# First-pass evacuation of the gathered expert inputs from PSUM, divided between the Activation and Vector engines by bank

A Trainium2 kernel in raw Bass, reviewed for correctness before it was run.

## The reference

~~~python
import jax, jax.numpy as jnp
from jax import lax
import numpy as np
D_MODEL = 1024
BATCH = 1
SEQ = 256
DEPTH = 1
DEC_BATCH = 8
DEC_SEQ = 1
PAST_LEN = 2048
PAGE_SIZE = 128
D_CONV = D_MODEL // 2
CONV_GROUPS = 4
CONV_WIDTH = 3
D_REC = D_MODEL // 2
N_REC_HEADS = 4
HEAD_K = D_REC // N_REC_HEADS
HEAD_V = D_REC // N_REC_HEADS
D_MIX = D_CONV + D_REC
CHUNK = 64
N_META = 16
N_EXPERTS = 32
TOP_K = 4
D_FF = D_MODEL
SWIGLU_LIMIT = 7.0
SWIGLU_ALPHA = 1.702
EPS = 1e-5
SPLIT_SIZES = (D_CONV, D_CONV, D_CONV, D_REC, D_REC, D_REC, D_REC)
SPLIT_POINTS = tuple(int(p) for p in np.cumsum(SPLIT_SIZES)[:-1])
D_IN = sum(SPLIT_SIZES)
kernel_name = "hymba_conv_hgrn2_moe_step"
def _rmsnorm(x, g):
    xf = x.astype(jnp.float32)
    out = xf * lax.rsqrt(jnp.mean(xf * xf, axis=-1, keepdims=True) + EPS)
    return (out * g.astype(jnp.float32)).astype(x.dtype)
def _gla_chunk(S0, q, k, v, logf):
    b = jnp.cumsum(logf.astype(jnp.float32), axis=2)
    C = q.shape[2]
    causal = jnp.tril(jnp.ones((C, C), dtype=bool))
    diff = b[:, :, :, None, :] - b[:, :, None, :, :]
    decay = jnp.exp(jnp.where(causal[:, :, None], diff, -jnp.inf))
    scores = jnp.einsum('bhtk,bhsk,bhtsk->bhts', q, k, decay)
    o = (jnp.einsum('bhts,bhsv->bhtv', scores, v)
         + jnp.einsum('bhtk,bhkv->bhtv', q * jnp.exp(b), S0))
    b_last = b[:, :, -1:, :]
    S_new = (jnp.exp(b_last[:, :, 0, :])[..., None] * S0
             + jnp.einsum('bhsk,bhsv->bhkv', k * jnp.exp(b_last - b), v))
    return S_new.astype(S0.dtype), o.astype(q.dtype)
def _gla_scan(S0, q, k, v, logf, chunk):
    Bn, H, T, _ = q.shape
    n = T // chunk
    def split(a):
        return jnp.moveaxis(a.reshape(Bn, H, n, chunk, a.shape[-1]), 2, 0)
    def step(S, xs):
        return _gla_chunk(S, *xs)
    S, o = lax.scan(step, S0, (split(q), split(k), split(v), split(logf)))
    return S, jnp.moveaxis(o, 0, 2).reshape(Bn, H, T, -1)
def _token_mixers(u, conv_buf, S0, conv_w, lb, rec_gain, segments):
    Bn, T, _ = u.shape
    bg, cg, hv, q, fx, iv, og = jnp.split(u, SPLIT_POINTS, axis=-1)
    bx = bg * hv
    xp = jnp.concatenate([conv_buf.astype(bx.dtype), bx], axis=1)
    conv = sum(conv_w[j] * xp[:, j:j + T] for j in range(CONV_WIDTH))
    y_conv = cg * conv
    new_buf = xp[:, T:]
    f = lb.astype(u.dtype) + (1 - lb.astype(u.dtype)) * jax.nn.sigmoid(fx)
    logf = jnp.log(f)
    kk = 1 - f
    def heads(a, d):
        return a.reshape(Bn, T, N_REC_HEADS, d).transpose(0, 2, 1, 3)
    qh, kh, vh, lfh = heads(q, HEAD_K), heads(kk, HEAD_K), heads(iv, HEAD_V), heads(logf, HEAD_K)
    S = S0
    outs = []
    start = 0
    for length, chunk in segments:
        sl = slice(start, start + length)
        S, o = _gla_scan(S, qh[:, :, sl], kh[:, :, sl], vh[:, :, sl], lfh[:, :, sl], chunk)
        outs.append(o)
        start += length
    o = jnp.concatenate(outs, axis=2)
    of = o.astype(jnp.float32)
    o = (of * lax.rsqrt(jnp.mean(of * of, axis=-1, keepdims=True) + EPS)).astype(u.dtype)
    o = o.transpose(0, 2, 1, 3).reshape(Bn, T, D_REC)
    y_rec = o * rec_gain * jax.nn.silu(og)
    return jnp.concatenate([y_conv, y_rec], axis=-1), new_buf, S
def _moe(x, router_w, router_b, w1, b1, w2, b2):
    logits = x.astype(jnp.float32) @ router_w.astype(jnp.float32) + router_b.astype(jnp.float32)
    top_logits, top_idx = lax.top_k(logits, TOP_K)
    gates = jax.nn.softmax(top_logits, axis=-1)
    combine = jnp.einsum('tk,tke->te', gates,
                         jax.nn.one_hot(top_idx, N_EXPERTS, dtype=jnp.float32)).astype(x.dtype)
    out = jnp.zeros_like(x)
    for e in range(N_EXPERTS):
        a = x @ w1[e] + b1[e]
        glu = jnp.minimum(a[:, ::2], SWIGLU_LIMIT)
        lin = jnp.clip(a[:, 1::2], -SWIGLU_LIMIT, SWIGLU_LIMIT)
        act = glu * jax.nn.sigmoid(SWIGLU_ALPHA * glu) * (lin + 1)
        out = out + combine[:, e:e + 1] * (act @ w2[e] + b2[e])
    return out
def setup_inputs(seed: int = 0) -> dict:
    key = jax.random.key(seed)
    ks = jax.random.split(key, 20)
    f32 = jnp.float32
    nrm = lambda k, shape, s: jax.random.normal(k, shape, f32) * s
    return {
        "x_prompt": nrm(ks[0], (BATCH, SEQ, D_MODEL), 1.0),
        "x_sample": nrm(ks[1], (DEC_BATCH, DEC_SEQ, D_MODEL), 1.0),
        "state_conv": nrm(ks[2], (DEPTH, DEC_BATCH, CONV_WIDTH - 1, D_CONV), 1.0),
        "state_rec": nrm(ks[3], (DEPTH, DEC_BATCH, N_REC_HEADS, HEAD_K, HEAD_V), 0.5),
        "meta_tokens": nrm(ks[4], (N_META, D_MODEL), 1.0),
        "norm_mix": 1.0 + nrm(ks[5], (DEPTH, D_MODEL), 0.02),
        "w_in": nrm(ks[6], (DEPTH, D_MODEL, D_IN), D_MODEL ** -0.5),
        "conv_w": nrm(ks[7], (DEPTH, CONV_WIDTH, D_CONV), CONV_WIDTH ** -0.5),
        "rec_lower_bound": nrm(ks[8], (DEPTH + 1, D_REC), 0.1),
        "rec_norm": 1.0 + nrm(ks[9], (DEPTH, D_REC), 0.02),
        "w_out": nrm(ks[10], (DEPTH, D_MIX, D_MODEL), D_MIX ** -0.5),
        "norm_ffn": 1.0 + nrm(ks[11], (DEPTH, D_MODEL), 0.02),
        "router_w": nrm(ks[12], (DEPTH, D_MODEL, N_EXPERTS), D_MODEL ** -0.5),
        "router_b": nrm(ks[13], (DEPTH, N_EXPERTS), 0.01),
        "expert_w1": nrm(ks[14], (DEPTH, N_EXPERTS, D_MODEL, 2 * D_FF), D_MODEL ** -0.5),
        "expert_b1": nrm(ks[15], (DEPTH, N_EXPERTS, 2 * D_FF), 0.01),
        "expert_w2": nrm(ks[16], (DEPTH, N_EXPERTS, D_FF, D_MODEL), D_FF ** -0.5),
        "expert_b2": nrm(ks[17], (DEPTH, N_EXPERTS, D_MODEL), 0.01),
        "norm_final": 1.0 + nrm(ks[18], (D_MODEL,), 0.02),
    }
def reference(x_prompt, x_sample, state_conv, state_rec, meta_tokens, norm_mix, w_in,
              conv_w, rec_lower_bound, rec_norm, w_out, norm_ffn, router_w, router_b,
              expert_w1, expert_b1, expert_w2, expert_b2, norm_final):
    Bp = x_prompt.shape[0]
    meta = jnp.broadcast_to(meta_tokens.astype(x_prompt.dtype), (Bp, N_META, D_MODEL))
    h_p = jnp.concatenate([meta, x_prompt], axis=1)
    h_s = x_sample
    lb_all = jnp.cumsum(jax.nn.softmax(rec_lower_bound.astype(jnp.float32), axis=0), axis=0)
    conv_p_l, rec_p_l, conv_s_l, rec_s_l = [], [], [], []
    for l in range(DEPTH):
        Lp = h_p.shape[1]
        Bs, Ls = h_s.shape[0], h_s.shape[1]
        n_p = Bp * Lp
        tok = jnp.concatenate([h_p.reshape(-1, D_MODEL), h_s.reshape(-1, D_MODEL)], axis=0)
        u = _rmsnorm(tok, norm_mix[l]) @ w_in[l]
        u_p = u[:n_p].reshape(Bp, Lp, D_IN)
        u_s = u[n_p:].reshape(Bs, Ls, D_IN)
        zero_buf = jnp.zeros((Bp, CONV_WIDTH - 1, D_CONV), u.dtype)
        zero_S = jnp.zeros((Bp, N_REC_HEADS, HEAD_K, HEAD_V), u.dtype)
        y_p, cb_p, S_p = _token_mixers(u_p, zero_buf, zero_S, conv_w[l], lb_all[l], rec_norm[l],
                                       ((N_META, N_META), (Lp - N_META, CHUNK)))
        y_s, cb_s, S_s = _token_mixers(u_s, state_conv[l], state_rec[l], conv_w[l], lb_all[l],
                                       rec_norm[l], ((Ls, Ls),))
        conv_p_l.append(cb_p)
        rec_p_l.append(S_p)
        conv_s_l.append(cb_s)
        rec_s_l.append(S_s)
        mix = jnp.concatenate([y_p.reshape(-1, D_MIX), y_s.reshape(-1, D_MIX)], axis=0) @ w_out[l]
        h_p = h_p + mix[:n_p].reshape(Bp, Lp, D_MODEL)
        h_s = h_s + mix[n_p:].reshape(Bs, Ls, D_MODEL)
        if l == DEPTH - 1:
            h_p = h_p[:, N_META:]
        n_p = h_p.shape[0] * h_p.shape[1]
        tok = jnp.concatenate([h_p.reshape(-1, D_MODEL), h_s.reshape(-1, D_MODEL)], axis=0)
        ff = _moe(_rmsnorm(tok, norm_ffn[l]), router_w[l], router_b[l],
                  expert_w1[l], expert_b1[l], expert_w2[l], expert_b2[l])
        h_p = h_p + ff[:n_p].reshape(h_p.shape)
        h_s = h_s + ff[n_p:].reshape(h_s.shape)
    y_prompt = _rmsnorm(h_p, norm_final)
    y_sample = _rmsnorm(h_s, norm_final)
    new_conv_prompt = jnp.stack(conv_p_l, axis=0)
    new_rec_prompt = jnp.stack(rec_p_l, axis=0)
    new_conv_sample = jnp.stack(conv_s_l, axis=0)
    new_rec_sample = jnp.stack(rec_s_l, axis=0)
    return (y_prompt, y_sample, new_conv_prompt, new_rec_prompt, new_conv_sample, new_rec_sample)
_drawn_inputs = setup_inputs
def setup_inputs(seed=0):
    import zlib
    import numpy as np
    out = dict(_drawn_inputs(seed))
    spreads = {}
    factors = {'rec_norm': 2.934,
     'expert_b1': 8.0,
     'expert_b2': 8.0,
     'norm_final': 8.447,
     'router_b': 3.802}
    for name, (base, spread) in spreads.items():
        noise = np.random.default_rng([zlib.crc32(name.encode()), seed]).standard_normal(out[name].shape)
        drawn = base * np.exp(spread * noise) if base else spread * noise
        out[name] = __import__('jax').numpy.asarray(drawn.astype(out[name].dtype))
    for name, factor in factors.items():
        out[name] = (out[name] * factor).astype(out[name].dtype)
    return out
~~~

## The kernel before

This version failed with a data race:

~~~text
PsumBankConflict: PSUM bank conflict (core 0): Activation READ(ps) and the earlier DVE READ(ps) both use PSUM bank 6, partitions 0-31, and nothing orders them: the earlier instruction is DVE instruction #222 and engine Activation is only synchronized with DVE instructions through #219. Two engines may not access one 2048-byte PSUM bank within the same 32-partition quadrant at the same time, reads included and whether or not their bytes overlap (here partitions 0-127 on DVE and 0-127 on Activation): the bank is one single-ported RAM per partition and the hardware does not arbitrate. On trn2 the NEFF runs to completion and NRT reports TRAINIUM_NC_ERROR_TYPE_PSUM_COLLISION (NRT_EXEC_COMPLETED_WITH_ERR, code 1004), a colliding read can return corrupted data and a colliding Activation or DVE write is mostly dropped; measured for every pairing of a PE write, an Activation read or write and a DVE read or write in one block, clean across quadrants and across banks. Order the two with a semaphore wait, or put them on different banks. (neuron-cc's scheduler fences such pairs, in a pass concourse does not run; Tile serializes the accesses to each PSUM bank.)
[cut]
~~~

Parts that the change does not touch are left out, as marked.

~~~python
import concourse.bass as bass
from concourse import mybir
from contextlib import ExitStack
F32 = mybir.dt.float32
BF16 = mybir.dt.bfloat16
U32 = mybir.dt.uint32
I32 = mybir.dt.int32
ALU = mybir.AluOpType
ACT = mybir.ActivationFunctionType
AX = mybir.AxisListType
P = 128
D = 1024
KT = D // P
HALF = D // 2
NS, NM, NP = 8, 16, 256
S0C, P0C = 0, NS + NM
TOK = NS + NM + NP
NT = NP + NS
HEADS = 4
E = 32
TOPK = 4
CAP = 64
PASSES = -(-NT // CAP)
PAIRS = E // 2
SLOTS = 8
LOADS = 12
LEVELS = 7
EPS = 1e-5
LIMIT = 7.0
ALPHA = 1.702
BG, CG, HV, QG, FX, IV, OG = range(7)
ORDER = [2, 0, 1]
TILE_COL = [P0C, P0C + P, 0]
TILE_ROWS = [P, P, NS + NM]
WIDE = [4 * P, 4 * P, P]
def bcast(ap, shape):
    return ap.to_broadcast(shape)
def build_step(nc, x_prompt, x_sample, state_conv, state_rec, meta_tokens, norm_mix, w_in, conv_w,
# ... lines 39 to 42 left out
    with ctx:
        def sem(name):
            return ctx.enter_context(nc.semaphore(name))
        ring = ctx.enter_context(nc.sbuf_tensor("ring", [P, SLOTS, 4096], F32))
        ARENA = 23508
        mem = ctx.enter_context(nc.sbuf_tensor("mem", [P, ARENA], F32))
# ... lines 49 to 106 left out
        decay_all = small[:, 80:88]
        gffn_q = small[:, 118:126]
        hssq_left, hbias = small[:, 126:127], small[:, 127:128]
        hi = ring[:, 6, :]
# ... lines 111 to 133 left out
        H_AT = [0, P + NS, P]
# ... lines 135 to 166 left out
        late = from_(lb2, HALF, 512)
        xgT4 = from_(xT, 2 * D).rearrange("p (k t s) -> p k t s", k=2, t=KT)
        glu, sig, lin = [from_(vtok, D, D * n) for n in range(3)]
        actT3 = cut(sig, P)
# ... lines 171 to 175 left out
        ps = ctx.enter_context(nc.psum_tensor("ps", [P, 8, 512], F32))
# ... lines 177 to 213 left out
        logit_ps, gate_sub, gate_exp, member_sb, pos_ps, count_ps, combT_ps, combT_sb = [
            sem(n) for n in ("logit_ps", "gate_sub", "gate_exp", "member_sb", "pos_ps",
                             "count_ps", "combT_ps", "combT_sb")]
        comb_sb, max_sb, oh0_sb, xgT0_dve = [sem(n) for n in ("comb_sb", "max_sb", "oh0_sb", "xgT0_dve")]
        pos_moved, oh_sb, ohg_sb, xgT_ps, xgT_sb, ohgT_ps, ohgT_sb, b1_sb = [
            sem(n) for n in ("pos_moved", "oh_sb", "ohg_sb", "xgT_ps", "xgT_sb", "ohgT_ps", "ohgT_sb",
                             "b1_sb")]
        a_ps, w_used, glu_sb, sig_sb, lin_sb, gl_sb, act_sb, actT_ps, actT_sb, y_sb = [
# ... lines 222 to 225 left out
        STEPS = [(c, l) for c in range(2) for l in range(LEVELS + 1)]
        PIECES = []
# ... lines 228 to 237 left out
        PROJ = [(g, j) for j in range(4) for g in (BG, HV)] + [(CG, j) for j in range(4)]
        SCHEDULE = []
        for n, proj in enumerate(PROJ):
            SCHEDULE.append(("proj", proj))
            SCHEDULE += PIECES[4 * n:4 * n + 4]
        SCHEDULE += PIECES[4 * len(PROJ):]
        SCORES = [p for p in PIECES if p[0] in ("diag", "score")]
        def score_no(s):
# ... lines 246 to 353 left out
        def _(pool):
# ... lines 355 to 364 left out
            pool.memset(eps_col, EPS)
            pool.dma_start(gffn_q.rearrange("p (u a) -> p u a", a=2),
                           norm_ffn[0].rearrange("(u q a) -> q u a", a=2, q=P)).then_inc(gffn_in, 16)
            keep(ident, ALU.not_equal, 0, 1, [[-1, P]], 1.0).then_inc(ident_sb, 1)
# ... lines 369 to 374 left out
            link(keep(cut(suffix_s, 32), ALU.is_ge, NS + NM - 1, -1, [[32, HEADS], [0, 32]]))
            halves = []
            for l in range(LEVELS):
                h = 1 << l
                nb = P // (2 * h)
                sp_l = spans3[:, l].rearrange("p (m a i) -> p m a i", a=2, i=h)
                bl_l = blocks3[:, l].rearrange("p (m a i) -> p m a i", a=2, i=h)
                halves.append((h, nb, sp_l, bl_l))
            for h, nb, sp_l, bl_l in halves:
                keep(sp_l[:, :, 1], ALU.is_ge, -h, 1, [[-2 * h, nb], [0, h]])
                keep(sp_l[:, :, 0], ALU.is_ge, -1, 1, [[-2 * h, nb], [-1, h]])
                keep(bl_l[:, :, 1], ALU.is_ge, 0, 1, [[-2 * h, nb], [0, h]])
                last = pool.memset(bl_l[:, :, 0], 0.0)
            link(last)
            for h, nb, sp_l, bl_l in halves:
                keep(sp_l[:, :, 1], ALU.is_ge, h, -1, [[2 * h, nb], [1, h]])
                keep(sp_l[:, :, 0], ALU.is_ge, h - 1, -1, [[2 * h, nb], [0, h]])
# ... lines 392 to 422 left out
            pool.dma_start(new_conv_sample[0].rearrange("b i n -> (b i) n"), ncrow[2:2 + 2 * NS, :])\
                .then_inc(conv_out, 16)
            pool.wait_ge(score_sb, len(SCORES))
            pool.memset(route[:, 0:480], 0.0)
            pool.memset(member_b3[:, 2], 0.0)
# ... lines 428 to 442 left out
            pool.wait_ge(hrec_sb, 1)
            link(pool.tensor_scalar(in_unit(rest3[0:NS, 2]), by_unit(h3[0:NS, 2]), hrstd[0:NS, 2:3], None, ALU.mult))
            pool.wait_ge(hi_sb, 1)
            pool.tensor_tensor(rest3[0:NS, 2], rest3[0:NS, 2], hi_s, ALU.subtract).then_inc(pool_parts, 1)
# ... lines 447 to 451 left out
        def _(act):
# ... lines 453 to 522 left out
                    if tails > 2:
                        act.wait_ge(khat_sb, tails - 2)
                    act.activation(tail3[:, tails % 2, 0:WIDE[a]], ps[:, 4, 0:WIDE[a]], ACT.Exp)\
                        .then_inc(tail_exp, 1)
            for c in range(2):
                act.wait_ge(o_ps, c + 1)
                act.activation(ex3[:, c], ps[:, c, :], ACT.Square).then_inc(osq_sb, 1)
            act.wait_ge(os_sb, 1)
            act.activation(tail3[:, 0, 0:P], oS, ACT.Square, accum_out=ossq[:, 8:9]).then_inc(osq_sb, 1)
            act.wait_ge(oss_sb, 2)
            act.wait_ge(osq_sb, 3)
            act.activation(orstd, ossq, ACT.Sqrt, bias=eps_col, scale=1.0 / P).then_inc(osq_sb, 1)
            act.wait_ge(mix_ps, 1)
            for g in range(1, 4):
                act.activation(hs_parts[g - 1], ps[32 * g:32 * g + NS, 2, :], ACT.Copy).then_inc(hs_sb, 1)
            def root_of(nth, i, bias):
                r = [P, P, NS][i]
                act.activation(hrstd[0:r, i:i + 1], hssq[0:r, i:i + 1], ACT.Sqrt, bias=bias[0:r],
                               scale=1.0 / D).then_inc(hrstd_act, 1)
            act.wait_ge(h_sb, 1)
            act.activation(rest3[0:NS, 2], h3[0:NS, 2], ACT.Square, accum_out=hssq[0:NS, 2:3]).then_inc(h_sq, 1)
            act.wait_ge(h_sq, 1)
            root_of(1, 2, eps_col)
            act.wait_ge(hT_ps, 1)
            act.activation(hT3[:, :, P:P + NS], ps[:, 3, 0:KT * NS].rearrange("p (t b) -> p t b", t=KT), ACT.Copy)\
                .then_inc(hT_act, 1)
            act.wait_ge(b1_sb, 1)
            act.wait_ge(hrec_sb, 1)
            act.activation(in_unit(hn_hi_mid_lo[2][0:NS, 0, :]), by_unit(h3[0:NS, 2]), ACT.Copy,
                           scale=hrstd[0:NS, 2:3]).then_inc(hi_sb, 1)
            act.wait_ge(h_sb, 3)
            act.activation(rest3[:, 0], h3[:, 0], ACT.Square, accum_out=hssq[:, 0:1]).then_inc(h_sq, 1)
            act.wait_ge(h_sq, 2)
            root_of(2, 0, eps_col)
            act.wait_ge(pool_parts, 1)
            act.activation(hn_hi_mid_lo[2][0:NS, 1, :], rest3[0:NS, 2], ACT.Copy).then_inc(mid_sb, 1)
            act.wait_ge(hrec_sb, 2)
            act.activation(in_unit(hn_hi_mid_lo[0][:, 0, :]), by_unit(h3[:, 0]), ACT.Copy,
                           scale=hrstd[:, 0:1]).then_inc(hi_sb, 1)
            act.wait_ge(hT_ps, 2)
            act.activation(hT3[:, 0:4, 0:P], ps[:, 0, :].rearrange("p (t b) -> p t b", t=4), ACT.Copy).then_inc(hT_act, 1)
            act.wait_ge(h_sb, 4)
            act.activation(rest3[:, 1, 0:HALF], h3[:, 1, 0:HALF], ACT.Square, accum_out=hssq_left).then_inc(h_sq, 1)
            act.wait_ge(rest_sb, 1)
            act.activation(hn_hi_mid_lo[0][:, 1, :], rest3[:, 0], ACT.Copy).then_inc(mid_sb, 1)
            act.wait_ge(logitT_ps, 1)
            act.activation(logitT[:, 0:P + NS], ps[:, 2, 0:P + NS], ACT.Copy).then_inc(hT_act, 1)
            act.wait_ge(hT_ps, 3)
            act.activation(hT3[:, 0:4, P + NS:NT], ps[:, 6, :].rearrange("p (t b) -> p t b", t=4), ACT.Copy)\
                .then_inc(hT_act, 1)
            act.wait_ge(h_sb, 5)
            act.activation(rest3[:, 1, HALF:D], h3[:, 1, HALF:D], ACT.Square, accum_out=hssq[:, 1:2]).then_inc(h_sq, 1)
            act.wait_ge(h_sq, 4)
            act.wait_ge(hrec_sb, 3)
            root_of(3, 1, hbias)
            act.wait_ge(hrec_sb, 4)
            for half in range(2):
                at = slice(half * HALF, (half + 1) * HALF)
                act.activation(hn_hi_mid_lo[1][:, 0, at], h3[:, 1, half:D:2], ACT.Copy,
                               scale=hrstd[:, 1:2]).then_inc(hi_sb, 1)
            for half in range(2):
                at = slice(half * HALF, (half + 1) * HALF)
                act.wait_ge(rest_sb, 2 + half)
                act.activation(hn_hi_mid_lo[1][:, 1, at], rest3[:, 1, at], ACT.Copy).then_inc(mid_sb, 1)
            def copy_xgT(n, k, share=4):
                for half in range(2):
                    act.wait_ge(xgT_ps, n * 2 + half + 1)
                    for q in range(share):
                        last = act.activation(xgT4[:, k, 4 * half + q], ps[:, 6 + half, q * P:(q + 1) * P], ACT.Copy,
                                              scale=gffn_q[:, 4 * half + q:4 * half + q + 1])
                    last.then_inc(xgT_sb, 1)
            def pair(c, i, k, last):
                n = num(c, i, k)
                for half in range(2):
                    act.wait_ge(glu_sb, n * 2 + half + 1)
                    at = slice(half * HALF, (half + 1) * HALF)
                    act.activation(sig[:, at], glu[:, at], ACT.Sigmoid, scale=ALPHA).then_inc(sig_sb, 1)
                if not last:
                    copy_xgT(n + 1, 1 - k)
                act.wait_ge(ohgT_ps, n + 1)
                act.activation(ohgT, ps[:, 4, 0:NT], ACT.Copy).then_inc(ohgT_sb, 1)
                for half in range(2):
                    act.wait_ge(actT_ps, n * 2 + half + 1)
                    act.activation(actT3[:, 4 * half:4 * half + 4],
                                   ps[:, 6 + half, :].rearrange("p (t s) -> p t s", t=4), ACT.Copy)\
                        .then_inc(actT_sb, 1)
                act.wait_ge(w_used, n * LOADS + LOADS)
                act.activation(ysb, psY, ACT.Copy).then_inc(y_sb, 1)
            def first_pass(c):
                act.wait_ge(gffn_in, 16)
                copy_xgT(0, 0, share=2)
                act.wait_ge(gate_sub, 1)
                act.activation(gate4, gate4, ACT.Exp).then_inc(gate_exp, 1)
                act.wait_ge(combT_ps, 1)
                act.activation(combT, ps[0:E, 5, 0:NT], ACT.Copy).then_inc(combT_sb, 1)
                each_pair(act, c, pair)
            def later_pass(c):
                copy_xgT(c * PAIRS, 0)
                each_pair(act, c, pair)
            run_passes(act, first_pass, later_pass)
            act.wait_ge(fin_sum, 1)
            act.activation(late0, late[CAP:CAP + NS, :], ACT.Copy).then_inc(late_sb, 1)
            for i in range(3):
                r = [P, P, NS][i]
                if i == 2:
                    act.wait_ge(fin_sum, 2)
                act.activation(fsq[0:r], h3[0:r, i], ACT.Square, accum_out=fssq[0:r, i:i + 1]).then_inc(h_sq, 1)
                act.wait_ge(h_sq, 3 + i + 1)
                act.activation(frstd[0:r, i:i + 1], fssq[0:r, i:i + 1], ACT.Sqrt, bias=eps_col[0:r],
                               scale=1.0 / D).then_inc(hrstd_act, 1)
        @block.vector
        def _(dve):
            linked = [0]
            def link(ins):
                linked[0] += 1
                ins.then_inc(dve_link, 1)
                dve.wait_ge(dve_link, linked[0])
            dve.wait_ge(ident_sb, 1)
            eye = ident.rearrange("p (h b) -> p b h", b=32)[:, 0:NS]
            dve.tensor_reduce(own, eye, AX.X, ALU.add).then_inc(own_sb, 1)
            dve.tensor_reduce(head, cut(ident, 32), AX.X, ALU.add)
            link(dve.tensor_reduce(meta_of, cut(ident, 32)[:, :, NS:NS + NM], AX.X, ALU.add))
            dve.tensor_reduce(meta_row, meta_of, AX.X, ALU.add).then_inc(own_sb, 1)
            dve.wait_ge(gains_ps, 1)
            dve.tensor_copy(gains, ps[:, 7, 0:32]).then_inc(gains_sb, 1)
            dve.wait_ge(gains_ps, 2)
            dve.tensor_copy(cT4, ps[:, 6, 0:64].rearrange("p (g b i) -> p g b i", g=4, i=2)).then_inc(gains_sb, 1)
            for i in range(3):
                r = TILE_ROWS[i]
                dve.wait_ge(rstd_x, i + 1)
                link(dve.reciprocal(rstd[0:r, i:i + 1], rstd[0:r, i:i + 1]))
                dve.tensor_scalar(xn3[0:r, i], x3[0:r, i], rstd[0:r, i:i + 1], None, ALU.mult).then_inc(xn_sb, 1)
            dve.wait_ge(lb_in, 16)
            link(dve.tensor_tensor(lbtmp, lb3[:, 0], lb3[:, 1], ALU.max))
            dve.tensor_tensor(lb3, lb3, bcast(lbtmp.unsqueeze(1), [P, 2, 512]), ALU.subtract).then_inc(lb_sub, 1)
            dve.wait_ge(gains_sb, 1)
            for t in range(1, KT, 2):
                dve.wait_ge(xT_ps, t + 1)
                dve.tensor_scalar(xT3[:, t], ps[:, t, 0:TOK], gmix[:, t:t + 1], None, ALU.mult)\
                    .then_inc(xT_dve, 1)
            dve.wait_ge(lb_exp, 1)
            link(dve.tensor_tensor(lbtmp, lb3[:, 0], lb3[:, 1], ALU.add))
            link(dve.reciprocal(lbtmp, lbtmp))
            link(dve.tensor_tensor(lb3[:, 0], lb3[:, 0], lbtmp, ALU.mult))
            link(dve.tensor_scalar(lb3[:, 1], lb3[:, 0], -1.0, 1.0, ALU.mult, ALU.add))
            for h in range(HEADS):
                rows = slice(32 * h, 32 * h + 32)
                last = dve.tensor_copy(lb_s3[rows], lb3[rows, :, h * P:(h + 1) * P])
            link(last)
            for i in range(3):
                f = ftmp3[:, i, 0:WIDE[i]]
                bound = lb3 if i < 2 else lb_s3
                dve.wait_ge(fx_exp, i + 1)
                link(dve.tensor_scalar(f, f, 1.0, None, ALU.add))
                link(dve.reciprocal(f, f))
                link(dve.tensor_tensor(f, f, bound[:, 1], ALU.mult))
# ... lines 679 to 681 left out
            for i in range(3):
                g = sog3[:, i] if i < 2 else sogS
                o = ps[:, 2 + i, :] if i < 2 else ps[:, 4, 0:P]
                dve.wait_ge(og_exp, i + 1)
                link(dve.tensor_scalar(g, g, 1.0, None, ALU.add))
                link(dve.reciprocal(g, g))
                dve.tensor_tensor(g, g, o, ALU.mult).then_inc(sog_sb, 1)
# ... lines 689 to 698 left out
            for what, a in SCHEDULE:
                if what == "proj" and a[0] == HV:
# ... lines 701 to 707 left out
                    w = [gconv[:, 4 * n + j:4 * n + j + 1] for n in range(3)]
                    dve.tensor_scalar(y, bx3[:, j, P0C:TOK], w[2], None, ALU.mult)
                    link(dve.tensor_scalar(ys, bx3[:, j, 0:NS], w[2], None, ALU.mult))
                    dve.scalar_tensor_tensor(y, bx3[:, j, P0C - 1:TOK - 1], w[1], y, ALU.mult, ALU.add)
                    link(dve.scalar_tensor_tensor(ys, cT4[:, j, :, 1], w[1], ys, ALU.mult, ALU.add))
# ... lines 713 to 773 left out
            dve.tensor_copy(srec3[:, 0], ps[:, 5, :]).then_inc(state_sb, 1)
            dve.wait_ge(ex_used, len(STEPS))
            for c in range(2):
                dve.wait_ge(state_ps, c + 2)
# ... lines 778 to 892 left out
                dve.wait_ge(mid_sb, 3 + half)
                dve.tensor_tensor(hn_hi_mid_lo[1][:, 2, at], rest3[:, 1, at], hn_hi_mid_lo[1][:, 1, at], ALU.subtract)\
                    .then_inc(lo_sb, 1)
            rest_of(0)
            places(1, 2).then_inc(oh0_sb, 1)
            rest_of(1)
            lo_of(0)
            lo_of(1)
            def of_pair(ap3, p):
                return bcast(ap3[:, :, bass.ds(p * 2, 2)].unsqueeze(3), [P, 3, 2, CAP])
            def choose(k, p):
                return dve.tensor_copy(sel4[:, k], bcast(stack[0:96, bass.ds(p * 2, 2)].unsqueeze(2), [96, 2, CAP]))
            def one_hots(n, k, p, first=False):
                choose(k, p)
                dve.tensor_tensor(oh5[:, k], of_pair(posm3, p),
                                  bcast(iota64.unsqueeze(1).unsqueeze(1), [P, 3, 2, CAP]), ALU.is_equal)\
                    .then_inc(oh_sb, 1)
                dve.wait_ge(oh_sb, n + 1)
                dve.tensor_tensor(ohg5[:, k], oh5[:, k], of_pair(comb3, p), ALU.mult).then_inc(ohg_sb, 1)
            def add_rows(nth):
                dve.wait_ge(rows_ps, nth * 3 + 1)
                dve.tensor_tensor(h3[0:NS, 2, 0:HALF], h3[0:NS, 2, 0:HALF], ps[0:NS, 5, :], ALU.add)
                dve.tensor_tensor(late[CAP:CAP + NS, :], late[CAP:CAP + NS, :], ps[CAP:CAP + NS, 5, :], ALU.add)\
                    .then_inc(added, 1)
                for m in range(2):
                    dve.wait_ge(rows_ps, nth * 3 + 2 + m)
                    dve.tensor_tensor(h3[:, m], h3[:, m],
                                      ps[:, 2 * m:2 * m + 2, :].rearrange("p a n -> p (a n)"), ALU.add)\
                        .then_inc(added, 1)
            def pair(c, i, k, last, adds=True, first=False):
                n = num(c, i, k)
                if not last:
                    if not first:
                        dve.wait_ge(ohgT_ps, n)
                    one_hots(n + 1, 1 - k, i * 2 + k + 1)
                if not first:
                    dve.wait_ge(y_sb, n)
                for half in range(2):
                    at = slice(half * HALF, (half + 1) * HALF)
                    if half == 0:
                        dve.wait_ge(a_ps, n + 1)
                    else:
                        dve.wait_ge(w_used, n * LOADS + 8)
                    dve.tensor_scalar(glu[:, at], psA[:, half * D:(half + 1) * D:2], LIMIT, None, ALU.min)\
                        .then_inc(glu_sb, 1)
                    dve.tensor_scalar(lin[:, at], psA[:, half * D + 1:(half + 1) * D:2], -LIMIT, LIMIT, ALU.max,
                                      ALU.min).then_inc(lin_sb, 1)
                for half in range(2):
                    at = slice(half * HALF, (half + 1) * HALF)
                    dve.wait_ge(lin_sb, n * 2 + half + 1)
                    dve.scalar_tensor_tensor(lin[:, at], lin[:, at], 1.0, glu[:, at], ALU.add, ALU.mult)\
                        .then_inc(gl_sb, 1)
                for half in range(2):
                    at = slice(half * HALF, (half + 1) * HALF)
                    dve.wait_ge(gl_sb, n * 2 + half + 1)
                    dve.wait_ge(sig_sb, n * 2 + half + 1)
                    dve.tensor_tensor(lin[:, at], lin[:, at], sig[:, at], ALU.mult).then_inc(act_sb, 1)
                if adds:
                    add_rows(n)
            def first_pass(c):
                dve.wait_ge(rec_out, 16)
                dve.wait_ge(conv_out, 32)
                choose(0, 0).then_inc(oh_sb, 1)
                dve.wait_ge(gffn_in, 16)
                for half in range(2):
                    dve.wait_ge(xgT_ps, half + 1)
                    for q in range(2, 4):
                        last = dve.tensor_scalar(xgT4[:, 0, 4 * half + q], ps[:, 6 + half, q * P:(q + 1) * P],
                                                 gffn_q[:, 4 * half + q:4 * half + q + 1], None, ALU.mult)
                    last.then_inc(xgT0_dve, 1)
                dve.tensor_tensor(gate4, top8[:, :, 0:TOPK], bcast(top8[:, :, 0:1], [P, 3, TOPK]), ALU.subtract)\
                    .then_inc(gate_sub, 1)
                dve.wait_ge(count_ps, 1)
                link(dve.tensor_reduce(maxcount, ps[:, 4, 0:E], AX.X, ALU.max))
                dve.tensor_copy(maxcount_i, maxcount).then_inc(max_sb, 1)
                dve.wait_ge(gate_exp, 1)
                link(dve.tensor_reduce(gsum, gate4, AX.X, ALU.add))
                link(dve.reciprocal(gsum, gsum))
                link(dve.tensor_tensor(gate4, gate4, bcast(gsum.unsqueeze(2), [P, 3, TOPK]), ALU.mult))
                for i in range(3):
                    r = [P, P, NS][i]
                    link(dve.tensor_tensor(eq_all[0:r, i], eq_all[0:r, i],
                                           bcast(gate4[0:r, i].unsqueeze(2), [r, TOPK, E]), ALU.mult))
                    last = dve.tensor_reduce(comb3[0:r, i], eq_all[0:r, i].rearrange("p j e -> p e j"), AX.X, ALU.add)
                last.then_inc(comb_sb, 1)
                dve.wait_ge(comb_sb, 1)
                dve.tensor_tensor(ohg5[:, 0], oh5[:, 0], of_pair(comb3, 0), ALU.mult).then_inc(ohg_sb, 1)
                link(dve.memset(late[CAP:CAP + NS, :], 0.0))
                pair(c, 0, 0, False, first=True)
                pair(c, 0, 1, False)
                each_pair(dve, c, pair, start=1)
                add_rows(PAIRS)
            def later_pass(c):
                dve.wait_ge(ohgT_ps, c * PAIRS)
                dve.tensor_scalar(posm3, posm3, -float(CAP), None, ALU.add).then_inc(pos_moved, 1)
                dve.wait_ge(pos_moved, c)
                one_hots(c * PAIRS, 0, 0)
                pair(c, 0, 0, False, adds=False)
                pair(c, 0, 1, False)
                each_pair(dve, c, pair, start=1)
                add_rows(c * PAIRS + PAIRS)
            run_passes(dve, first_pass, later_pass)
            dve.memset(small[:, 91:92], 0.0).then_inc(fin_sum, 1)
            dve.wait_ge(late_sb, 1)
            dve.tensor_tensor(h3[0:NS, 2, HALF:D], h3[0:NS, 2, HALF:D], late0, ALU.add).then_inc(fin_sum, 1)
            dve.wait_ge(gfin_in, 16)
            for i in range(3):
                r = [P, P, NS][i]
                dve.wait_ge(hrstd_act, 3 + i + 1)
                link(dve.reciprocal(frstd[0:r, i:i + 1], frstd[0:r, i:i + 1]))
                dve.scalar_tensor_tensor(h3[0:r, i], h3[0:r, i], frstd[0:r, i:i + 1], gfin[0:r],
                                         ALU.mult, ALU.mult).then_inc(fin_sb, 1)
        @block.tensor
        def _(pe):
            mm = pe.matmul
            pe.wait_ge(ident_sb, 1)
            pe.wait_ge(gain_in, 64)
            pe.transpose(ps[:, 7, 0:32], gain_rows, ident[0:32, 0:32]).then_inc(gains_ps, 1)
            pe.wait_ge(crow_in, 16)
            for g in range(4):
                last = pe.transpose(ps[:, 6, 16 * g:16 * g + 16], crow[:, g * P:(g + 1) * P],
                                    ident[0:2 * NS, 0:2 * NS])
            last.then_inc(gains_ps, 1)
            for i in range(3):
                pe.wait_ge(xn_sb, i + 1)
                if i == 0:
                    pe.wait_ge(gains_sb, 2)
                for t in range(KT):
                    r, at = TILE_ROWS[i], TILE_COL[i]
                    last = pe.transpose(ps[:, t, at:at + r], xn3[0:r, i, t * P:(t + 1) * P], ident[0:r, 0:r])
                    if i == 2:
                        last.then_inc(xT_ps, 1)
            def rows_of(g, i, bank, done, first=False):
                at = TILE_COL[i]
# ... lines 1027 to 1137 left out
            def recur(c):
# ... lines 1139 to 1143 left out
                last.then_inc(o_ps, 1)
            pe.wait_ge(score_sb, len(SCORES))
            pe.wait_ge(snew_sb, 2 * HEADS)
            for h in range(HEADS):
# ... lines 1148 to 1151 left out
                last.then_inc(os_ps, 1)
            pe.wait_ge(ex_used, len(STEPS))
            recur(0)
            recur(1)
# ... lines 1156 to 1158 left out
            last.then_inc(ncrow_ps, 1)
            def mix(i, first, halves=(0, 1), steps=range(4)):
                for n in halves:
                    for t in steps:
                        k = t if first else 4 + t
# ... lines 1164 to 1193 left out
            def turn_rows(i, bank, columns):
                r = [P, P, NS][i]
                out = ps[:, bank:bank + -(-len(columns) * r // 512), :].rearrange("p a n -> p (a n)")
                for t in columns:
                    at = (t - columns[0]) * r
                    last = pe.transpose(out[:, at:at + r], h3[0:r, i, t * P:(t + 1) * P], ident[0:r, 0:r])
                last.then_inc(hT_ps, 1)
            def route(at, width, steps, done=None):
                for t in steps:
                    g = t % 4
                    last = mm(ps[32 * g:32 * g + 32, 2, at:at + width], router3[:, t], hT3[:, t, at:at + width],
                              start=(t < 4), stop=(t >= 4))
                if done is not None:
                    last.then_inc(done, 1)
            def logits(i):
# ... lines 1209 to 1211 left out
            POS_ORDER = [2, 0, 1]
# ... lines 1213 to 1247 left out
            def gather_first(m, part, steps=range(KT)):
                for t in steps:
# ... lines 1250 to 1252 left out
                    if m == 1 and part == 2 and t % 4 == 3:
                        last.then_inc(xgT_ps, 1)
            pe.wait_ge(b1_sb, 1)
            pe.wait_ge(oh0_sb, 1)
            pe.wait_ge(pool_parts, 2)
            for part in range(3):
                gather_first(2, part)
            pe.wait_ge(member_sb, 3)
            positions(1).then_inc(pos_ps, 1)
            for n, m in enumerate(POS_ORDER):
                last = mm(ps[:, 4, 0:E], ones_b, member_b3[:, m], start=(n == 0), stop=(n == 2))
            last.then_inc(count_ps, 1)
            pe.wait_ge(lo_sb, 1)
            for part in range(3):
                gather_first(0, part)
            pe.wait_ge(oh0_sb, 2)
            for part, done in enumerate((hi_sb, mid_sb, lo_sb)):
                for half in range(2):
                    pe.wait_ge(done, (3, 3, 2)[part] + half)
                    gather_first(1, part, range(half, KT, 2))
            def gather(n, k):
                pe.wait_ge(oh_sb, n + 1)
                for t in range(KT):
                    out = ps[:, 6 + t // 4, (t % 4) * P:(t % 4 + 1) * P]
                    for m in range(3):
                        for part in range(3):
                            last = mm(out, hn_hi_mid_lo[m][:, part, part_cols(t)],
                                      oh5[:, k, m].rearrange("p e s -> p (e s)"),
                                      start=(m == 0 and part == 0), stop=(m == 2 and part == 2))
                    if t % 4 == 3:
                        last.then_inc(xgT_ps, 1)
            def bias(k):
                for b in range(4):
                    mm(ps[:, b, :], sel4[:, k].rearrange("p e s -> p (e s)"),
                       b1_parts[0:96, b * 512:(b + 1) * 512], start=True, stop=False)
            def rows(m, left, right):
                r = [P, P, NS][m]
                for half in range(2):
                    to = ps[:, 2 * m + half, :] if m < 2 else ps[CAP * half:CAP * half + NS, 5, :]
                    last = mm(to, left[:, m * P:m * P + r], right[:, half * HALF:(half + 1) * HALF],
                              start=True, stop=True)
                last.then_inc(rows_ps, 1)
            def rows_of_y(n):
                pe.wait_ge(y_sb, n)
                for m in (2, 0, 1):
                    rows(m, ohgT, ysb)
            def rows_of_b2():
                pe.wait_ge(b2_in, 16)
                pe.wait_ge(combT_sb, 1)
                for m in (2, 0, 1):
                    rows(m, combT, b2_sb)
            def turn_comb():
                pe.wait_ge(comb_sb, 1)
                for i in range(3):
                    r = [P, P, NS][i]
                    last = pe.transpose(ps[0:E, 5, i * P:i * P + r], comb3[0:r, i], ident[0:r, 0:r])
                last.then_inc(combT_ps, 1)
                pe.wait_ge(max_sb, 1)
            def pair(c, i, k, last, adds="y", first=False):
                n = num(c, i, k)
                if adds == "y":
                    pe.wait_ge(added, n * 3)
                if adds == "none":
                    pe.wait_ge(added, n * 3 + 3)
                bias(k)
                pe.wait_ge(xgT_sb, n * 2 + 2)
                if first:
                    pe.wait_ge(xgT0_dve, 2)
                for t in range(KT):
                    if t % 2 == 0:
                        slot = [landed(pe, c, i, k, t + e) for e in range(2)]
                    for b in range(4):
                        for e in range(2):
                            col = (t % 2) * 2 * D + b * HALF
                            done = mm(ps[CAP * e:CAP * e + CAP, b, :], xgT4[:, k, t, CAP * e:CAP * e + CAP],
                                      ring[:, slot[e], col:col + HALF], start=False, stop=(t == KT - 1))
                            if t % 2 and b == 3:
                                done.then_inc(w_used, 1)
                        if t == KT - 1 and b == 1:
                            done.then_inc(a_ps, 1)
                if not last:
                    gather(n + 1, 1 - k)
                pe.wait_ge(lin_sb, n * 2 + 2)
                if adds == "y":
                    rows_of_y(n)
                if adds == "b2":
                    turn_comb()
                    rows_of_b2()
                pe.wait_ge(ohg_sb, n + 1)
                if adds == "none":
                    pe.wait_ge(y_sb, n)
                for m in range(3):
                    r = [P, P, NS][m]
                    done = pe.transpose(ps[:, 4, m * P:m * P + r], ohg5[0:r, k, m].rearrange("p e s -> p (e s)"),
                                        ident[0:r, 0:r])
                done.then_inc(ohgT_ps, 1)
                if not last:
                    pe.wait_ge(xgT_sb, n * 2 + 4)
                for half in range(2):
                    pe.wait_ge(act_sb, n * 2 + half + 1)
                    for q in range(4):
                        done = pe.transpose(ps[:, 6 + half, q * P:(q + 1) * P],
                                            lin[:, half * HALF + q:(half + 1) * HALF:4], ident)
                    done.then_inc(actT_ps, 1)
                pe.wait_ge(ohgT_sb, n + 1)
                pe.wait_ge(added, n * 3 + 1)
                for t in range(KT):
                    if t % 4 == 0:
                        pe.wait_ge(actT_sb, n * 2 + t // 4 + 1)
                    if t % 4 == 0:
                        slot = [landed(pe, c, i, k, 8 + t // 2 + e) for e in range(2)]
                    for half in range(2):
                        for e in range(2):
                            col = (t % 4) * D + half * HALF
                            done = mm(ps[CAP * e:CAP * e + CAP, 4 + half, :], actT3[:, t, CAP * e:CAP * e + CAP],
                                      ring[:, slot[e], col:col + HALF], start=(t == 0), stop=(t == KT - 1))
                            if t % 4 == 3 and half:
                                done.then_inc(w_used, 1)
            def first_pass(c):
                pe.wait_ge(oh_sb, 1)
                pair(c, 0, 0, False, adds="b2", first=True)
                pair(c, 0, 1, False)
                each_pair(pe, c, pair, start=1)
                pe.wait_ge(added, PAIRS * 3)
                rows_of_y(PAIRS)
            def later_pass(c):
                gather(c * PAIRS, 0)
                pair(c, 0, 0, False, adds="none")
                pair(c, 0, 1, False)
                each_pair(pe, c, pair, start=1)
                pe.wait_ge(added, (c + 1) * PAIRS * 3)
                rows_of_y(c * PAIRS + PAIRS)
            run_passes(pe, first_pass, later_pass)
INPUTS = ["x_prompt", "x_sample", "state_conv", "state_rec", "meta_tokens", "norm_mix", "w_in", "conv_w",
          "rec_lower_bound", "rec_norm", "w_out", "norm_ffn", "router_w", "router_b", "expert_w1", "expert_b1",
          "expert_w2", "expert_b2", "norm_final"]
OUTPUT_SHAPES = [(1, NP, D), (NS, 1, D), (1, 1, 2, HALF), (1, 1, HEADS, P, P), (1, NS, 2, HALF),
                 (1, NS, HEADS, P, P)]
def kernel(**inputs):
# ... lines 1392 to 1396 left out
    for name in INPUTS:
        a = np.ascontiguousarray(inputs[name])
        arrays[f"in_{name}"] = a
        args.append(nc.dram_tensor(f"in_{name}", a.shape, mybir.dt.from_np(a.dtype), kind="ExternalInput").ap())
    for i, shape in enumerate(OUTPUT_SHAPES):
        args.append(nc.dram_tensor(f"out_{i}", shape, F32, kind="ExternalOutput").ap())
    build_step(nc, *args)
    r = run_bass_kernel_spmd(nc, [arrays], core_ids=[0])
    return tuple(r.results[0][f"out_{i}"] for i in range(len(OUTPUT_SHAPES)))
~~~

## The change

The first gather leaves the transposed expert inputs in PSUM banks 6 and 7, and two engines share the work of scaling them into `xgT4`. The new split is by bank: Activation takes bank 6 (row blocks 0 to 3) as soon as it is complete, and DVE takes bank 7 (row blocks 4 to 7). `copy_xgT` receives a list of halves and raises `xgT_sb` by two in total however many halves it copies. The tensor engine's waits for pair 0 keep their `xgT_sb` count and now need one increment of `xgT0_dve`.

~~~diff
--- before.py
+++ after.py
@@ -583,15 +583,15 @@
             for half in range(2):
                 at = slice(half * HALF, (half + 1) * HALF)
                 act.wait_ge(rest_sb, 2 + half)
                 act.activation(hn_hi_mid_lo[1][:, 1, at], rest3[:, 1, at], ACT.Copy).then_inc(mid_sb, 1)
-            def copy_xgT(n, k, share=4):
-                for half in range(2):
+            def copy_xgT(n, k, halves=range(2)):
+                for half in halves:
                     act.wait_ge(xgT_ps, n * 2 + half + 1)
-                    for q in range(share):
+                    for q in range(4):
                         last = act.activation(xgT4[:, k, 4 * half + q], ps[:, 6 + half, q * P:(q + 1) * P], ACT.Copy,
                                               scale=gffn_q[:, 4 * half + q:4 * half + q + 1])
-                    last.then_inc(xgT_sb, 1)
+                    last.then_inc(xgT_sb, 2 // len(halves))
             def pair(c, i, k, last):
                 n = num(c, i, k)
                 for half in range(2):
                     act.wait_ge(glu_sb, n * 2 + half + 1)
@@ -609,9 +609,9 @@
                 act.wait_ge(w_used, n * LOADS + LOADS)
                 act.activation(ysb, psY, ACT.Copy).then_inc(y_sb, 1)
             def first_pass(c):
                 act.wait_ge(gffn_in, 16)
-                copy_xgT(0, 0, share=2)
+                copy_xgT(0, 0, halves=[0])
                 act.wait_ge(gate_sub, 1)
                 act.activation(gate4, gate4, ACT.Exp).then_inc(gate_exp, 1)
                 act.wait_ge(combT_ps, 1)
                 act.activation(combT, ps[0:E, 5, 0:NT], ACT.Copy).then_inc(combT_sb, 1)
@@ -953,14 +953,13 @@
                 dve.wait_ge(rec_out, 16)
                 dve.wait_ge(conv_out, 32)
                 choose(0, 0).then_inc(oh_sb, 1)
                 dve.wait_ge(gffn_in, 16)
-                for half in range(2):
-                    dve.wait_ge(xgT_ps, half + 1)
-                    for q in range(2, 4):
-                        last = dve.tensor_scalar(xgT4[:, 0, 4 * half + q], ps[:, 6 + half, q * P:(q + 1) * P],
-                                                 gffn_q[:, 4 * half + q:4 * half + q + 1], None, ALU.mult)
-                    last.then_inc(xgT0_dve, 1)
+                dve.wait_ge(xgT_ps, 2)
+                for q in range(4):
+                    last = dve.tensor_scalar(xgT4[:, 0, 4 + q], ps[:, 7, q * P:(q + 1) * P], gffn_q[:, 4 + q:5 + q],
+                                             None, ALU.mult)
+                last.then_inc(xgT0_dve, 1)
                 dve.tensor_tensor(gate4, top8[:, :, 0:TOPK], bcast(top8[:, :, 0:1], [P, 3, TOPK]), ALU.subtract)\
                     .then_inc(gate_sub, 1)
                 dve.wait_ge(count_ps, 1)
                 link(dve.tensor_reduce(maxcount, ps[:, 4, 0:E], AX.X, ALU.max))
@@ -1316,9 +1315,9 @@
                     pe.wait_ge(added, n * 3 + 3)
                 bias(k)
                 pe.wait_ge(xgT_sb, n * 2 + 2)
                 if first:
-                    pe.wait_ge(xgT0_dve, 2)
+                    pe.wait_ge(xgT0_dve, 1)
                 for t in range(KT):
                     if t % 2 == 0:
                         slot = [landed(pe, c, i, k, t + e) for e in range(2)]
                     for b in range(4):
~~~

## The check

The check is the build for the chip, then a run in the instruction-level simulator with its race detector on. The run must end, and the outputs must be finite and agree with the reference within bounds. The ways it can end:

A. it passes
B. a data race: two accesses to the same memory (SBUF, PSUM or DRAM) that nothing orders, a PSUM bank conflict among them
C. a semaphore race: a wait that different increments can meet, or an increment or clear that is not ordered with a wait and can change what the wait sees
D. deadlock or hang: instructions wait on each other for ever, whether the build finds the cycle, the simulator stops, or the run times out
E. NaN or inf turns up in an output or on the way
F. wrong values: finite, but they differ from the reference by more than the check allows
G. a read of memory that was never written or still holds another tile's data, or an access out of bounds
H. the build refuses the kernel: no space, an operand or instruction that the hardware rules do not allow, or a check of the builder such as low-precision accumulation
I. the chip stops the program with an error

## The review, before the run

**The reported conflict.** Activation and DVE both read bank 6, because each took two of the four column blocks in each bank. Now Activation reads only `ps[:, 6 + half, ...]` with `halves=[0]`, which is bank 6, and DVE reads only `ps[:, 7, ...]`. Activation's next PSUM access follows `act.wait_ge(gate_sub, 1)`, which DVE raises after its bank 7 reads. The pair is closed.

**PE writes against these reads.** In the last `gather_first` round (`m == 1`, `part == 2`) the steps run 0, 2, 4, 6 and then 1, 3, 5, 7. `xgT_ps` becomes 1 after t=3, when blocks 0 to 3 of bank 6 are complete. It becomes 2 after t=7, when bank 7 is complete. Activation waits for 1 and may read bank 6 while PE still writes bank 7, which is a different bank. DVE waits for 2.

The next PE writes to banks 6 and 7 are in `gather(1, 1)`. They come after `pe.wait_ge(xgT_sb, n * 2 + 2)` and `pe.wait_ge(xgT0_dve, 1)`, so both readers have finished.

**Counts.**
- First copy: `2 // len([0])` is 2, and pair 0 waits for 2.
- Every other copy: `2 // len(range(2))` is 1 for each half, so pair 1's data brings the total to 4, matching `n * 2 + 4` at n=0.
- Later pairs and passes still add two each, so the totals match `num`.
- `xgT0_dve` gets one increment and its visible wait asks for one.
- All `xgT_sb` increments come from Activation in order, so no wait can be met by the wrong increment.

**SBUF `xgT4`.** Activation writes `[:, 0, 0:4]` and DVE writes `[:, 0, 4:8]`, which are disjoint. The region reuses `xT`. Before raising `xgT_ps`, PE waited for `mid_sb` 4, `lo_sb` 3 and `pool_parts` 2. Those cover Activation's and DVE's work before `first_pass`, so moving blocks between the engines loses no ordering. The rewrite of `k=0` by `copy_xgT(2, 0)` follows `gather(2, 0)`, which PE issues after it has read pair 0's blocks.

**Indices.** For t = 4+q the code uses bank 7, columns `q*P`, gain `gffn_q[:, 4 + q:5 + q]` and target `xgT4[:, 0, 4 + q]`. All match `6 + t // 4` and `t % 4` in `gather`. Both engines wait for `gffn_in` 16 first.

**Deadlock.** DVE now waits for `xgT_ps` 2 at once. PE's gather needs `lo_sb`, `mid_sb` and `hi_sb`, all raised before `first_pass`. Activation then needs `gate_sub`, which follows DVE's copies. PE needs `comb_sb`, `max_sb` and `combT_sb` only after pair 0's first matmuls. There is no cycle.

**Other banks in the newly reached stretch.**
- `bias(0)` writes banks 0 to 3 after PE has synchronised with both earlier readers.
- DVE reads the counts in bank 4, and PE waits for `max_sb` before it transposes `ohg5` there.
- Activation reads `combT` from bank 5, and `combT_sb` precedes the next PE write.
- `psY` in banks 4 and 5 is guarded by `ohgT_sb` and by `added` at `n * 3 + 1`.

**Numerics.** The data is the same, scaled by the same gain on another engine. DVE and Activation both compute in fp32 internally, so no meaningful difference is expected.

**Least trusted.** `last.then_inc(xgT_sb, 2 // len(halves))` puts an increment of 2 on a compute instruction. The Trainium skill's overview page lists compute semaphores as incrementing by 1, and every other visible compute increment here is 1. If the builder enforces that, it would refuse the kernel. It reads as a convention beside the DMA's 16, and nothing shown enforces it. A second doubt is that the previous run stopped at this conflict, so it did not check what follows. The visible part of that stretch holds up, but some lines are hidden.

Chances: A 77%, B 7%, C 2%, D 3%, E 1%, F 2%, G 1%, H 6%, I 1%.

Forecast: A

## The result

The version failed with a data race.

~~~text
RaceCondition: Single-core race (core 0)
READ(mem) without proper synchronization with prior op WRITE(mem) which is Activation instruction #316, but this READ is only synchronized with Activation instructions through #314.
Prior Instruction I-1392 : ACT Activation out=[dt.float32@mem_set+9056:[[23508, 128], [1, 1024]], dt.float32@mem_set+2366:[[23508, 128], [1, 1]]] in=[dt.float32@mem_set+5984:[[23508, 128], [1, 1024]], 0, 1, 0] func=ActivationFunctionType.Square  update:S[h_sq]++1
Current Instruction I-1394 : ACT Activation wait:S[h_sq]>=4 out=[dt.float32@mem_set+2369:[[23508, 128], [1, 1]]] in=[dt.float32@mem_set+2366:[[23508, 128], [1, 1]], dt.float32@mem_set+2372:[[23508, 128], [1, 1]], 0.0009765625, 0] func=ActivationFunctionType.Sqrt  update:S[hrstd_act]++1
~~~

## The repair

A later version passed the same check. Against the failing version:

~~~diff
--- before.py
+++ after.py
@@ -621,19 +621,19 @@
                 each_pair(act, c, pair)
             run_passes(act, first_pass, later_pass)
             act.wait_ge(fin_sum, 1)
             act.activation(late0, late[CAP:CAP + NS, :], ACT.Copy).then_inc(late_sb, 1)
             for i in range(3):
                 r = [P, P, NS][i]
                 if i == 2:
                     act.wait_ge(fin_sum, 2)
                 act.activation(fsq[0:r], h3[0:r, i], ACT.Square, accum_out=fssq[0:r, i:i + 1]).then_inc(h_sq, 1)
-                act.wait_ge(h_sq, 3 + i + 1)
+                act.wait_ge(h_sq, 4 + i + 1)
                 act.activation(frstd[0:r, i:i + 1], fssq[0:r, i:i + 1], ACT.Sqrt, bias=eps_col[0:r],
                                scale=1.0 / D).then_inc(hrstd_act, 1)
         @block.vector
         def _(dve):
             linked = [0]
             def link(ins):
                 linked[0] += 1
                 ins.then_inc(dve_link, 1)
                 dve.wait_ge(dve_link, linked[0])
~~~

## Why

**The fault.** It is in the final normalisation on Activation, which the diff under review does not touch:

`act.activation(fsq[0:r], h3[0:r, i], ACT.Square, accum_out=fssq[0:r, i:i + 1]).then_inc(h_sq, 1)`
`act.wait_ge(h_sq, 3 + i + 1)`

The Sqrt that follows reads `fssq[0:r, i:i + 1]`, which the Square has just accumulated. The wait is there to order the two, so it must ask for the value that this Square's own increment produces. It asks for one less.

**The count.** Before this loop, the visible Activation code raises `h_sq` four times:
- the Square of `h3[0:NS, 2]` makes it 1;
- the Square of `h3[:, 0]` makes it 2;
- the Square of `h3[:, 1, 0:HALF]` into `hssq_left` makes it 3;
- the Square of `h3[:, 1, HALF:D]` makes it 4, and the code then says `act.wait_ge(h_sq, 4)`.

There are three tiles but four increments, because tile 1 is squared in two halves. In the final loop the Squares therefore bring `h_sq` to 5, 6 and 7, while the waits ask for 4, 5 and 6. At `i == 0` the wait was already met before the Square was issued. At `i == 1` and `i == 2` the previous trip's Square is enough. No Sqrt waits for its own Square.

**The message.** The prior instruction is a Square over 128 partitions by 1024 columns, with an accumulator at `mem_set+2366`, raising `h_sq`. The current one is a Sqrt with `wait:S[h_sq]>=4`, input at `mem_set+2366` and scale 0.0009765625, which is 1/1024 or `1.0 / D`. A 1024-wide Square paired with a wait of 4 is the trip `i == 0`. The earlier wait for 4 follows a Square that is only `HALF` wide. The detector does not accept program order on Activation as ordering, so the read is unordered with the accumulator write.

**The repair.** Its single changed line, `act.wait_ge(h_sq, 4 + i + 1)`, asks for 5, 6 and 7. Each value is reached only when that trip's Square completes, so it orders the real dependency and does not merely silence the check. The repaired version passed, which also speaks against any `h_sq` increments hidden in the omitted lines.

DVE's `dve.wait_ge(hrstd_act, 3 + i + 1)` correctly stays at 3. `root_of` runs three times, once per tile, and raises `hrstd_act` once each.

**What is unrelated.** The split by bank in `copy_xgT`, the DVE copy from bank 7 and the `xgT0_dve` count have no part in this failure. They remain in the version that passed, so the bank conflict is gone and `then_inc(xgT_sb, 2 // len(halves))` was accepted. The faulty wait is already in the earlier version, whose run was stopped by the bank conflict.

**Not settled.** Only the race of the first trip was reported. The races at `i == 1` and `i == 2` follow from the arithmetic and no run shows them separately. Nor does any run show the values that would result.

## On a chip

Harm is likely: the Sqrt could take a stale sum of squares, giving wrong row scales in the final normalisation without any error. The Trainium skill's page "VectorE: DVE Perf Modes" reports that a ScalarE accumulator output used as the next operation's scale was read stale on trn2 when no semaphore separated them. Here the sum is the next operation's input tensor, so the same outcome is inferred from that measurement and the code, and no chip run is shown.

## The review in hindsight

The step that went wrong is this: "the previous run stopped at this conflict, so it did not check what follows. The visible part of that stretch holds up, but some lines are hidden." The first sentence is right, and it called for checking everything after the conflict, to the end of the kernel. The check of "Other banks in the newly reached stretch" ended at `psY` and dealt with PSUM banks only. The final normalisation was taken as sound without counting `h_sq`, although its Activation and Vector lines were printed.

The count needed only Activation's visible code. The four `then_inc(h_sq, 1)` before `first_pass`, and the line `act.wait_ge(h_sq, 4)`, put the starting value at 4 or more. Set against that, `act.wait_ge(h_sq, 3 + i + 1)` asks for 4 at `i == 0`, a value already reached before the Square is issued.

The part about the change itself was right. The bank split did close the conflict, and the increment of 2, named as the least trusted place, was accepted in the version that passed. The chance for B was set at 7% with the kernel's tail left uncounted.

## What to carry to other kernels

When a run stopped at its first error, the code after that point is unverified, and a fix for that error exposes all of it: count every semaphore there to the end, including in lines the change leaves alone. For a semaphore reused by a later phase, add up all earlier increments and check that each wait asks for the value its own producer brings. Work split into halves can add increments, so the number of tiles need not be the base. An accumulator output read by the next instruction on the same engine needs such a wait, since program order does not make it safe.
